# A change to a kernel

A Trainium2 kernel in Tile. Each change is traced through the code before it is run; then its result is given, and at the end why.

## The inputs

From the reference program:

~~~python
D_MODEL = 1024
BATCH = 1
SEQ = 2048
DEPTH = 1
DEC_BATCH = 8
DEC_SEQ = 8
PAST_LEN = 4096
PAGE_SIZE = 128
ATT_HEADS = 8
ATT_KV_HEADS = 2
ATT_GROUP = ATT_HEADS // ATT_KV_HEADS
ATT_HEAD_DIM = 64
ATT_WIDTH = ATT_HEADS * ATT_HEAD_DIM
KV_WIDTH = ATT_KV_HEADS * ATT_HEAD_DIM
WINDOW = 128
ATT_BLOCK = 128
ROPE_THETA = 10000.0
GLA_HEADS = 4
GLA_WIDTH = D_MODEL // 2
GLA_DV = GLA_WIDTH // GLA_HEADS
GLA_KEY_WIDTH = GLA_WIDTH // 2
GLA_DK = GLA_KEY_WIDTH // GLA_HEADS
GLA_GATE_RANK = 16
GLA_GATE_TAU = 16.0
GLA_CHUNK = 16
EPS = 1e-6
NEG = -1e30
IN_COLS = 2 * ATT_WIDTH + 2 * KV_WIDTH + 2 * GLA_KEY_WIDTH + 2 * GLA_WIDTH + GLA_GATE_RANK + 2 * D_MODEL
kernel_name = "hybrid_swa_sink_gla_parallel_adaln_step"
_drawn_inputs = setup_inputs
def setup_inputs(seed: int = 0) -> dict:
    key = jax.random.key(seed)
    ks = jax.random.split(key, 24)
    f32 = jnp.float32
    win = min(WINDOW, PAST_LEN)
    def nrm(k, shape, s=1.0):
        return jax.random.normal(k, shape, f32) * s
    return {
        'x_prompt': nrm(ks[0], (BATCH, SEQ, D_MODEL)),
        'x_sample': nrm(ks[1], (DEC_BATCH, DEC_SEQ, D_MODEL)),
        'cache_win_k': nrm(ks[2], (DEPTH, DEC_BATCH, win, ATT_KV_HEADS, ATT_HEAD_DIM)),
        'cache_win_v': nrm(ks[3], (DEPTH, DEC_BATCH, win, ATT_KV_HEADS, ATT_HEAD_DIM)),
        'state_gla': nrm(ks[4], (DEPTH, DEC_BATCH, GLA_HEADS, GLA_DK, GLA_DV)),
        'c_prompt': nrm(ks[5], (BATCH, D_MODEL)),
        'c_sample': nrm(ks[6], (DEC_BATCH, D_MODEL)),
        'norm_g': 1.0 + nrm(ks[7], (DEPTH, D_MODEL), 0.02),
        'w_ada': nrm(ks[8], (DEPTH, D_MODEL, 3 * D_MODEL), D_MODEL ** -0.5),
        'b_ada': nrm(ks[9], (DEPTH, 3 * D_MODEL), 0.02),
        'w_in': nrm(ks[10], (DEPTH, D_MODEL, IN_COLS), D_MODEL ** -0.5),
        'q_norm_g': 1.0 + nrm(ks[11], (DEPTH, ATT_HEAD_DIM), 0.02),
        'k_norm_g': 1.0 + nrm(ks[12], (DEPTH, ATT_HEAD_DIM), 0.02),
        'attn_sinks': nrm(ks[13], (DEPTH, ATT_HEADS), 0.5),
        'w_gla_gate': nrm(ks[14], (DEPTH, GLA_GATE_RANK, GLA_KEY_WIDTH), GLA_GATE_RANK ** -0.5),
        'b_gla_gate': nrm(ks[15], (DEPTH, GLA_KEY_WIDTH), 0.02),
        'gla_norm_g': 1.0 + nrm(ks[16], (DEPTH, GLA_DV), 0.02),
        'w_branch_att': nrm(ks[17], (DEPTH, ATT_WIDTH, D_MODEL), ATT_WIDTH ** -0.5),
        'w_branch_gla': nrm(ks[18], (DEPTH, GLA_WIDTH, D_MODEL), GLA_WIDTH ** -0.5),
        'w_out': nrm(ks[19], (DEPTH, D_MODEL, D_MODEL), D_MODEL ** -0.5),
    }
def setup_inputs(seed=0):
    import zlib
    import numpy as np
    out = dict(_drawn_inputs(seed))
    spreads = {}
    factors = {'q_norm_g': 200.0,
     'k_norm_g': 26.575,
     'attn_sinks': 200.0,
     'b_gla_gate': 4.985,
     'gla_norm_g': 61.586}
    for name, (base, spread) in spreads.items():
        noise = np.random.default_rng([zlib.crc32(name.encode()), seed]).standard_normal(out[name].shape)
        drawn = base * np.exp(spread * noise) if base else spread * noise
        out[name] = __import__('jax').numpy.asarray(drawn.astype(out[name].dtype))
    for name, factor in factors.items():
        out[name] = (out[name] * factor).astype(out[name].dtype)
    return out
~~~

## The kernel

This version passes the check below. Parts that the changes do not touch are left out, as marked.

~~~python
from contextlib import ExitStack, nullcontext
import numpy as np
import concourse.bass as bass
import concourse.tile as tile
from concourse import mybir
F32 = mybir.dt.float32
F32R = mybir.dt.float32r
I32 = mybir.dt.int32
AF = mybir.ActivationFunctionType
ALU = mybir.AluOpType
AX = mybir.AxisListType
PSUM = bass.MemoryType.PSUM
DRAM = bass.MemoryType.DRAM
P = 128
D = 1024
NC = 8
NPT = 16
ST = 64
EPS = 1e-6
NEG = -1e30
NB = 576
NQK = 640
NA1 = 784
SEG = {m: n for n, m in enumerate((2, 4, 8, 16, 32, 64, 128))}
def f(ap):
    return ap.bitcast(F32)
# ... lines 27 to 32 left out
def sample_view(t):
    return t.rearrange("p a d t -> p (a d t)")[:, :2 * NC * ST].rearrange("p (d a t) -> p d (a t)", d=NC, a=2)
def sample_product(nc, out, x, w, rows, cs):
    for r in rows:
        for b in range(2):
            nc.tensor.matmul(out, x[:, r], w[b][:, r, cs], start=(r == rows[0] and b == 0),
                             stop=(r == rows[-1] and b == 1))
def sample_sum(nc, dst, ps):
    nc.scalar.copy(dst, ps[ST:2 * ST])
    nc.vector.tensor_tensor(dst, ps[:ST], dst, op=ALU.add)
# ... lines 43 to 54 left out
    nc.scalar.activation(e, c, AF.Exp, scale=-1.0)
# ... lines 56 to 66 left out
    ps = pp.tile([P, 512], F32, tag="pt", name=name)
# ... lines 68 to 92 left out
            ps = pp.tile([P, 2, 9], F32, tag="pt", name=f"modT{d}")
# ... lines 94 to 99 left out
def rstd_small(k, pool, ssq, T, n, name, tag, bufs=4):
# ... lines 101 to 106 left out
def phase_a1(k, cp, dp):
    tc, nc, I, O = k.tc, k.nc, k.i, k.o
    k.h_dram = {}
    k.oa_dram = {}
    with ExitStack() as es:
        wp = es.enter_context(tc.tile_pool(name="a1w", bufs=1))
        hp = es.enter_context(tc.tile_pool(name="a1h", bufs=2))
        xp = es.enter_context(tc.tile_pool(name="a1x", bufs=2))
        rp = es.enter_context(tc.tile_pool(name="a1r", bufs=2))
        ps_d = es.enter_context(tc.tile_pool(name="a1pd", bufs=2, space=PSUM))
        ps_s = es.enter_context(tc.tile_pool(name="a1ps", bufs=3, space=PSUM))
        ps_o = es.enter_context(tc.tile_pool(name="a1po", bufs=1, space=PSUM))
        ps_t = es.enter_context(tc.tile_pool(name="a1pt", bufs=2, space=PSUM))
        whi = wp.tile([P, NC, NA1], F32R, tag="whi", name="whi")
        wlo = wp.tile([P, NC, NA1], F32R, tag="wlo", name="wlo")
        cw = es.enter_context(tc.tile_pool(name="a1c", bufs=1))
        ctx = {}
        def load(i):
            T = P if i < NPT else ST
            c = ctx[i] = {"T": T}
            c["x"] = xp.tile([P, D], F32, tag="x", name=f"x{i}", bufs=2)
            c["h"] = xp.tile([P, NC, P], F32, tag="h", name=f"h{i}", bufs=4)
            nc.sync.dma_start(c["x"][:T], I["x_prompt"][i * P:(i + 1) * P, :] if i < NPT else I["x_sample"])
            if i not in early:
                nc.sync.dma_start(c["h"][:, :, :T], I["xT_prompt"][i] if i < NPT else I["xT_sample"])
            c["trig"] = rp.tile([P, 2, 64], F32, tag="trig", name=f"trig{i}", bufs=4)
            nc.sync.dma_start(c["trig"], I["trig"][:, i])
        early = k.order1[:3]
        with tc.tile_pool(name="a1m", bufs=1) as mp:
# ... lines 136 to 138 left out
        sp = es.enter_context(tc.tile_pool(name="a1s", bufs=2, reuse_waits="tile"))
# ... lines 140 to 161 left out
                    pt = ps_o.tile([P, 4, P], F32, tag="po", name=f"pt{i}_{g}")
# ... lines 163 to 171 left out
                pt = ps_t.tile([P, 1, 512], F32, tag="pt", name=f"pt{i}")
# ... lines 173 to 182 left out
            hs = hp.tile([P, 2, NC, P], F32R, tag="hs", name=f"hs{i}")
# ... lines 184 to 205 left out
            raw = rp.tile([P, NA1], F32, tag="raw", name=f"raw{i}")
# ... lines 207 to 222 left out
            raw = rp.tile([P, NA1], F32, tag="raw", name=f"raw{i}")
            for lo, hi in ((0, 512), (512, NA1)):
                pd = ps_d.tile([P, 512], F32, tag="pd", name=f"pd{i}_{lo}")[:, :hi - lo]
# ... lines 226 to 231 left out
            sq = rp.tile([P, NQK], F32, tag="sq", name=f"sq{i}", bufs=1)
            nc.scalar.activation(sq[:T], raw[:T, 0:NQK], AF.Square)
            ss = sp.tile([P, 10], F32, tag="ss", name=f"ss{i}")
# ... lines 235 to 269 left out
            nm = sp.tile([P, n], F32, tag="nm", name=f"nm{i}")
            es_ = sp.tile([P, n], F32, tag="es", name=f"es{i}")
# ... lines 272 to 330 left out
            po = ps_o.tile([P, 4, P], F32, tag="po", name=f"po{i}")
# ... lines 332 to 334 left out
                    pt = ps_t.tile([P, 4, P], F32, tag="pt", name=f"pp{i}_{n}_{g}")
# ... lines 336 to 343 left out
            oT = sp.tile([P, 4, P], F32, tag="oT", name=f"oT{i}")
# ... lines 345 to 348 left out
        def attn_sample():
            c = ctx[NPT]
            q, kk, v, T = c["q"], c["k"], c["v"], ST
# ... lines 352 to 356 left out
            pq = ps_t.tile([P, 4, P], F32, tag="pt", name="spq")
# ... lines 358 to 373 left out
            for g in range(2):
                pt = ps_t.tile([P, 4, P], F32, tag="pt", name=f"spk{g}")
# ... lines 376 to 378 left out
            pt = ps_t.tile([P, 4, P], F32, tag="pt", name="spkn")
# ... lines 380 to 399 left out
            pt = ps_t.tile([P, 4, P], F32, tag="pt", name="spp0")
# ... lines 401 to 403 left out
            pt = ps_t.tile([P, 4, P], F32, tag="pt", name="spp1")
# ... lines 405 to 407 left out
            po = ps_o.tile([P, 4, P], F32, tag="po", name="spo")
            for kv in range(2):
                rows = slice(kv * 64, kv * 64 + 64)
# ... lines 411 to 417 left out
            oT = sp.tile([P, 4, ST], F32, tag="oT", name="soT")
            nc.scalar.copy(oT, po[:, :, :ST])
            od = dp.tile([P, 4, ST], F32, tag="od_s", name="od_s")
# ... lines 421 to 433 left out
        for fn in (front, dense):
            for i in early:
                fn(i)
        pipeline(tc, k.order1, ((front, 1, 40), (gate, 5, 0), (load, 0, 0), (a, 5, 0), (dense, 2, 120), (b, 6, 0), (rope, 3, 0)), skip=(load, front, dense))
def pipeline(tc, items, stages, skip=()):
    for n in range(len(items) + max(lag for _, lag, _ in stages)):
        for fn, lag, later in stages:
            if (3 if fn in skip else 0) <= n - lag < len(items):
                with tc.high_priority(offset=-later) if later else nullcontext():
                    fn(items[n - lag])
class G:
    def __init__(self, key, T, m0, C):
# ... lines 446 to 519 stand in the diff
            nc.vector.scalar_tensor_tensor(la, pz, 0.0, az, op0=ALU.min, op1=ALU.subtract)
            c["la"] = la
        def sums(i):
            c = ctx[i]
            T, g, la = c["T"], c["g"], c["la"]
            R = sp.tile([P, g.L + 1, 2, T], F32, tag="R", name=f"R{i}")
            K = sp.tile([P, g.L, 2, T], F32, tag="X", name=f"X{i}")
            flat = lambda ap: ap.rearrange("p j t -> p (j t)")
            nc.gpsimd.memset(K[:, :, 1, T - 1:], 0.0)
            for l, m in enumerate(g.ms[:-1] + [g.C]):
                z = seg[:, SEG[m], :2 * T]
                nc.vector.tensor_tensor_scan(flat(R[:, l]), z, flat(la), 0.0, ALU.mult, ALU.add)
                nc.vector.tensor_tensor_scan(flat(K[:, l])[:, 0:2 * T - 1][:, ::-1], flat(la)[:, 1:][:, ::-1],
                                             z[:, 1:][:, ::-1], 0.0, ALU.add, ALU.mult)
            nc.scalar.activation(R[:, :g.L], R[:, :g.L], AF.Exp, scale=1 / 16)
# ... lines 535 to 609 stand in the diff
        def levels(i):
# ... lines 611 to 617 stand in the diff
                    for j in range(2):
                        nc.tensor.matmul(pl[:T, l - l0, 2 * j:2 * j + 2, :H],
                                         Kl[:, l, j, :] if l < L - 1 else c["kT"][:, j, :T], Q[:, j, l],
                                         start=True, stop=True)
                for l in range(l0, min(L, l0 + 2)):
                    m = g.ms[l]
                    n = H // m
                    nc.vector.copy_predicated(
                        AT[:T].rearrange("p h (n s m) -> p h n s m", s=2, m=m)[:, :, :, 1, :],
                        g.mask[:T, l, :].rearrange("p (n m) -> p n m", m=m).unsqueeze(1).to_broadcast((T, 4, n, m)),
# ... lines 628 to 648 stand in the diff
                    for j in range(2):
                        nc.vector.scalar_tensor_tensor(S[:, j], st["S"][:, j], dec[:, j, 0], pS[:, j],
                                                       op0=ALU.mult, op1=ALU.add)
                st["S"] = S
                if i == NPT - 1:
# ... lines 654 to 677 stand in the diff
                    nc.gpsimd.tensor_tensor(S0[:, j], S0[:, j], dec[:, j].to_broadcast((P, 8, P)), op=ALU.mult)
                for b in range(0, 8, 2):
                    pS = ps_l.tile([P, 2, 2, P], F32, tag="l", name=f"g_ss{b}")
                    for u in range(2):
                        for h in range(4):
                            j, r = h // 2, slice(h % 2 * 64, h % 2 * 64 + 64)
                            nc.tensor.matmul(pS[r, j, u, :], km[:, b + u, h * 64:h * 64 + 64], v[:T, h * P:(h + 1) * P],
                                             start=True, stop=True, skip_group_check=True)
                    nc.vector.tensor_tensor(S0[:, :, b:b + 2], S0[:, :, b:b + 2], pS, op=ALU.add)
# ... lines 687 to 694 stand in the diff
            for h in range(4):
                nc.vector.tensor_scalar(dv[:T, h], dv[:T, h], rs[:T, h:h + 1], 1.0, op0=ALU.mult, op1=ALU.mult)
        def store(i):
            c = ctx[i]
            T, dv = c["T"], c["dv"]
# ... lines 700 to 718 stand in the diff
            raw = rp.tile([P, NC, 256], F32, tag="raw", name="r" + name)
            nc.sync.dma_start(raw, src)
            wp = wps[k.units % 3]
            e = nc.vector if k.units < 2 else nc.gpsimd
            k.units += 1
            hi = wp.tile([P, NC, 256], F32R, tag="hi", name="h" + name)
            lo = wp.tile([P, NC, 256], F32R, tag="lo", name="l" + name)
# ... lines 726 to 801 stand in the diff
                gates = {}
                for key, r0, r1 in (("p", 0, P), ("s", P, 192)):
                    if key == "p" or NPT in tl:
                        gates[key] = sp.tile([r1 - r0, 256], F32, tag="gate" + key, name=f"gate{key}{bi}_{e}")
                        nc.sync.dma_start(gates[key], k.gates[r0:r1, cs])
                for t, o0, T in zip(tl, offs, sizes):
                    src = I["x_prompt"][t * P:(t + 1) * P, cs] if t < NPT else I["x_sample"][:, cs]
# ... lines 809 to 825 stand in the diff
                    nc.sync.dma_start(dst, y[:T])
def gate_rows(k, sp, pp, dp):
    nc, I = k.nc, k.i
    k.gates = dp.tile([192, D], F32, tag="gates", name="gates")
    sel = sp.tile([P, 192], F32, tag="sel", name="sel", bufs=1)
    nc.sync.dma_start(sel, I["sel"])
    for n in range(2):
        cs = slice(n * 512, n * 512 + 512)
# ... lines 834 to 840 left out
        for c0, c1 in ((0, P), (P, 192)):
            pg = pp.tile([P, 512], F32, tag="pt", name=f"gb{n}_{c0}")
            nc.tensor.matmul(pg[:c1 - c0], sel[:, c0:c1], m, start=True, stop=True)
            gt = sp.tile([P, 512], F32, tag="oT", name=f"gate{n}_{c0}")
            nc.scalar.copy(gt[:c1 - c0], pg[:c1 - c0])
            nc.sync.dma_start(k.gates[c0:c1, cs], gt[:c1 - c0])
def build(tc, ins, outs):
    k = K(tc, ins, outs)
    nc = tc.nc
    k.order1, k.order2 = list(range(NPT)), list(range(NPT))
    k.order1.insert(13, NPT)
    k.order2.insert(14, NPT)
    with ExitStack() as es:
        cp = es.enter_context(tc.tile_pool(name="cp", bufs=1))
        dp = es.enter_context(tc.tile_pool(name="dp", bufs=1, space=DRAM))
        k.lr = cp.tile([P, 17, 17], F32, tag="lr", name="lr")
# ... lines 857 to 865 stand in the diff
    0.04216964915394783, 0.03162277862429619, 0.0237137358635664, 0.017782794311642647, 0.01333521492779255,
    0.009999999776482582, 0.007498942315578461, 0.005623413249850273, 0.0042169648222625256, 0.003162277862429619,
    0.0023713738191872835, 0.0017782794311642647, 0.0013335214462131262, 0.0010000000474974513,
    0.0007498941849917173, 0.000562341301701963, 0.00042169648804701865, 0.0003162277862429619,
# ... lines 870 to 879 left out
def prepare(inp):
# ... lines 881 to 897 left out
    a["b_adaT"] = c(x["b_ada"][0][:2048].reshape(2, NC, P).transpose(2, 0, 1))
    a["b_gate"] = c(x["b_ada"][0][2048:].reshape(1, D))
    a["norm_gT"] = c(x["norm_g"][0].reshape(NC, P).T)
    w = x["w_in"][0]
# ... lines 902 to 913 stand in the diff
    a["w_b"] = c(units(np.concatenate([x["w_branch_att"][0][perm], x["w_branch_gla"][0]], 0)))
    a["w_o"] = c(units(x["w_out"][0]))
    part = np.arange(P) % 32
    a["sel9"] = (part[:, None] == np.arange(9)[None]).astype(np.float32)
    row = np.concatenate([np.zeros(P, int), 1 + np.arange(64) // 8])
    a["sel"] = (part[:, None] == row[None]).astype(np.float32)
# ... lines 920 to 925 stand in the diff
    pos = np.concatenate([np.arange(2048), 4096 + np.arange(64) % 8, np.zeros(64)]).astype(np.float32)
    ang = (pos[:, None] * inv[None, :]).astype(np.float32)
    co, si = np.cos(ang), np.sin(ang)
    tr = np.stack([np.concatenate([co, co], 1), np.concatenate([-si, si], 1)], 1)
# ... lines 930 to 942 left out
    bl, gg, tt = r // 32, (r // 8) % 4, r % 8
# ... lines 944 to 975 left out
~~~

## The check

Each version is built for the chip and then run in the instruction-level simulator with its race detector on. The run must end, and the outputs must be finite and agree with the reference within bounds. A version can fail by a data race, a semaphore race, a deadlock, NaN or inf, wrong values, a read of memory that it has not written, or a refusal by the build. The simulator fills memory that was never written with NaN and refuses most reads of bytes that still belong to an earlier tile. Tile gives a tile its slot at its first write; tiles of one tag take their slots in the order in which the code first writes them, while other ready work may be reordered; a deadlock over slots is found when the kernel is built. The race detector takes semaphore waits and drains, with what follows from them, as order. Queue order serves between TensorE's matmuls and transposes, except in the row-tile case below; on another engine it does not order a compute instruction's write after an earlier compute instruction's read, whatever the distance. It also counts as data races, when nothing orders them, two engines on one PSUM bank and 32-partition quadrant, reads included; two matmuls from different row tiles of one tiling mode into one bank and quadrant; and two Pool instructions in which different Q7 cores both read or both write the same 16 partitions, the cores being counted from each operand's start partition. A wait on an engine's compute instruction covers its earlier compute instructions. Most reads of SBUF or PSUM bytes last written under another tensor's name are refused, padding included.

## Change 1, to the kernel above

~~~diff
--- before.py
+++ after.py
@@ -446,74 +446,81 @@
         self.key, self.T, self.H, self.C = key, T, T // 2, C
         self.ms = [m0 >> n for n in range(m0.bit_length())]
         self.L = len(self.ms)
-def phase_a2(k, cp, dp):
+def block_of(k, bi):
+    tl = k.blocks[bi]
+    sizes = [P if t < NPT else ST for t in tl]
+    N = sum(sizes)
+    offs = [int(o) for o in np.cumsum([0] + sizes)]
+    ns = 1 if N <= 512 else 2
+    return tl, sizes, offs, N, [(u * N // ns, (u + 1) * N // ns) for u in range(ns)]
+def product(nc, ps, spl, w, cs, rows, x, xr):
+    for n0, r in enumerate(rows):
+        for n, (a, b) in enumerate(((0, 0), (0, 1), (1, 0))):
+            for u, (s0, s1) in enumerate(spl):
+                nc.tensor.matmul(ps[u][:, :s1 - s0], w[a][:, r, cs:cs + P], x[:, b, xr[n0], s0:s1],
+                                 start=(n0 == 0 and n == 0), stop=(n0 == len(rows) - 1 and n == 2))
+def phase_gla(k, dp):
     tc, nc, I, O = k.tc, k.nc, k.i, k.o
     k.og_dram = {}
+    k.zm_dram = {}
+    nb = len(k.blocks)
     with ExitStack() as es:
-        wp = es.enter_context(tc.tile_pool(name="a2w", bufs=1, reuse_waits="tile"))
-        ps = lambda name, bufs: es.enter_context(tc.tile_pool(name=name, bufs=bufs, space=PSUM, reuse_waits="tile"))
-        ps_d, ps_z, ps_e, ps_t, ps_o, ps_l = ps("a2pd", 2), ps("a2pz", 1), ps("a2pe", 1), ps("a2pt", 1), ps("a2po", 1), ps("a2pl", 2)
-        whi = wp.tile([P, NC, 1024], F32R, tag="whi", name="w2hi")
-        wlo = wp.tile([P, NC, 1024], F32R, tag="wlo", name="w2lo")
-        wg = wp.tile([17, 256], F32, tag="wg", name="wg")
+        tp = lambda name, bufs, **kw: es.enter_context(tc.tile_pool(name=name, bufs=bufs, reuse_waits="tile", **kw))
+        wp, rp, hp = tp("gdw", 3), tp("gdr", 1), tp("gdh", 1)
+        qp, vp, ep, gw = tp("gdq", 2), tp("gdv", 7), tp("gde", 3), tp("gdg", 1)
+        sp = tp("gds", 1)
+        ps_d, ps_z, ps_t, ps_o, ps_l = (tp("gp" + n, m, space=PSUM) for n, m in (("d", 3), ("z", 1), ("t", 1), ("o", 1), ("l", 2)))
+        split = {}
+        def unit(bi, key, src):
+            w = wp.tile([P, 2, NC, 256], F32R, tag="w", name=f"w{bi}_{key}")
+            if bi == 0:
+                raw = rp.tile([P, NC, 256], F32, tag="raw", name=f"r_{key}")
+                nc.sync.dma_start(raw, src)
+                nc.scalar.copy(w[:, 0], raw)
+                nc.vector.tensor_tensor(w[:, 1], raw, f(w[:, 0]), op=ALU.subtract)
+                split[key] = dp.tile([P, 2, NC, 256], F32R, tag="sw_" + key, name="sw_" + key)
+                nc.sync.dma_start(f(split[key]), f(w))
+            else:
+                nc.sync.dma_start(f(w), f(split[key]))
+            return w[:, 0], w[:, 1]
+        wg = gw.tile([17, 256], F32, tag="wg", name="wg")
         nc.sync.dma_start(wg, I["w_gate"])
+        gg = gw.tile([P, 1], F32, tag="gg", name="gg")
+        nc.sync.dma_start(gg, I["gla_gT"])
+        seg = gw.tile([P, 7, 2 * P], F32, tag="seg", name="seg")
+        nc.sync.dma_start(seg, I["seg"])
+        head2 = gw.tile([P, 2], F32, tag="head2", name="head2")
+        nc.sync.dma_start(head2, I["head2"])
         def buffers(g):
             T, key = g.T, g.key
             g.mask = gw.tile([P, g.L, g.H], I32, tag="mask" + key, name="mask" + key)
             nc.sync.dma_start(g.mask[:T], I["mask" + key])
-            g.nb = 2 if T == P else 1
-            g.AT, g.Q, g.QB = [], [], []
-            for u in range(g.nb):
-                at = cw.tile([P, 4, T], F32, tag=f"AT{key}{u}", name=f"AT{key}{u}")
-                nc.gpsimd.memset(at, 0.0)
-                q = cw.tile([P, 2, g.L, 2, g.H], F32, tag=f"Q{key}{u}", name=f"Q{key}{u}")
-                nc.gpsimd.memset(q, 0.0)
-                if T == P:
-                    qb = cw.tile([P, 2, 2, T], F32, tag=f"QB{u}", name=f"QB{u}")
+            g.AT = gw.tile([P, 4, T], F32, tag="AT" + key, name="AT" + key)
+            nc.gpsimd.memset(g.AT, 0.0)
+            g.Q = gw.tile([P, 2, g.L, 2, g.H], F32, tag="Q" + key, name="Q" + key)
+            nc.gpsimd.memset(g.Q, 0.0)
+            if T == P:
+                g.QB = [gw.tile([P, 2, 2, T], F32, tag=f"QB{u}", name=f"QB{u}") for u in range(2)]
+                for qb in g.QB:
                     nc.gpsimd.memset(qb, 0.0)
-                    g.QB.append(qb)
-                g.AT.append(at)
-                g.Q.append(q)
-        qp = es.enter_context(tc.tile_pool(name="a2q", bufs=2, reuse_waits="tile"))
-        hp = es.enter_context(tc.tile_pool(name="a2h", bufs=3, reuse_waits="tile"))
-        ep = es.enter_context(tc.tile_pool(name="a2e", bufs=1, reuse_waits="tile"))
-        gw = es.enter_context(tc.tile_pool(name="a2g", bufs=1, reuse_waits="tile"))
-        vp = es.enter_context(tc.tile_pool(name="a2v", bufs=2, reuse_waits="tile"))
         gp, gs = G("p", P, 64, P), G("s", ST, 4, 8)
-        for d in range(0, NC, 2):
-            w = hp.tile([P, 2, 1024], F32, tag="hs", name=f"w2_{d}", bufs=3)
-            nc.sync.dma_start(w, I["w_a2"][:, d:d + 2, :])
-            for n in range(2):
-                nc.scalar.copy(whi[:, d + n, :], w[:, n])
-                nc.gpsimd.tensor_tensor(wlo[:, d + n, :], w[:, n], f(whi[:, d + n, :]), op=ALU.subtract)
-        cw = es.enter_context(tc.tile_pool(name="a2c", bufs=1, reuse_waits="tile"))
-        gg = gw.tile([P, 1], F32, tag="gg", name="gg")
-        nc.sync.dma_start(gg, I["gla_gT"])
-        seg = ep.tile([P, 7, 2 * P], F32, tag="seg", name="seg")
-        nc.sync.dma_start(seg, I["seg"])
         buffers(gp)
         buffers(gs)
-        sp = es.enter_context(tc.tile_pool(name="a2s", bufs=2, reuse_waits="tile"))
         st = {}
-        ctx = {}
-        def load(i):
-            T = P if i < NPT else ST
-            c = ctx[i] = {"T": T, "g": gp if i < NPT else gs}
-            c["hs"] = hp.tile([P, 2, NC, P], F32R, tag="hs", name=f"g_hs{i}", bufs=3)
-            nc.sync.dma_start(f(c["hs"] if i < NPT else sample_view(c["hs"])), f(k.h_dram[i]))
+        ctx = {i: {"T": P if i < NPT else ST, "g": gp if i < NPT else gs} for i in k.order2}
         def decay(i):
             c = ctx[i]
             T = c["T"]
             pz = ps_z.tile([P, 512], F32, tag="z", name=f"g_lr{i}")
             nc.tensor.transpose(pz[:17, :T], k.lr[:T, i, :], k.ident[:T, :T])
-            lrT = vp.tile([17, P], F32, tag="lrT", name=f"lrT{i}", bufs=1)
+            lrT = sp.tile([17, P], F32, tag="lrT", name=f"lrT{i}")
             nc.scalar.copy(lrT[:, :T], pz[:17, :T])
             pz = ps_z.tile([P, 2, P], F32, tag="z", name=f"g_z{i}")
             for j in range(2):
                 nc.tensor.matmul(pz[:, j, :T], wg[:, j * P:(j + 1) * P], lrT[:, :T], start=True, stop=True)
             pz = pz[:, :, :T]
-            az = qp.tile([P, 2, T], F32, tag="az", name=f"az{i}")
-            la = qp.tile([P, 2, T], F32, tag="la", name=f"la{i}")
+            az = sp.tile([P, 2, T], F32, tag="az", name=f"az{i}")
+            la = sp.tile([P, 2, T], F32, tag="la", name=f"la{i}", bufs=2)
             nc.scalar.activation(az, pz, AF.Abs)
             nc.scalar.activation(az, az, AF.Exp, scale=-1.0)
             nc.scalar.activation(az, az, AF.Ln, bias=1.0)
@@ -535,75 +542,43 @@
             nc.scalar.activation(R[:, g.L], la, AF.Exp, scale=1 / 16)
             nc.scalar.activation(K, K, AF.Exp, scale=1 / 16)
             c.update(R=R, K=K)
-        def project(i):
-            c = ctx[i]
-            T, hs = c["T"], c["hs"]
-            pd = [ps_d.tile([P, 512], F32, tag="pd", name=f"g_pd{i}_{u}") for u in range(2)]
-            q = qp.tile([P, 256], F32, tag="q", name=f"g_q{i}")
-            kk = qp.tile([P, 256], F32, tag="k", name=f"g_k{i}")
-            v = vp.tile([P, 512], F32, tag="v", name=f"g_v{i}", bufs=3)
-            if i == NPT:
-                for u in range(2):
-                    sample_product(nc, pd[u], sample_view(hs), (whi, wlo), range(NC), slice(u * 512, u * 512 + 512))
-                sample_sum(nc, q[:T], pd[0][:, 0:256])
-                nc.gpsimd.tensor_scalar(q[:T], q[:T], 0.125, 1.0, op0=ALU.mult, op1=ALU.mult)
-                sample_sum(nc, kk[:T], pd[0][:, 256:512])
-                sample_sum(nc, v[:T], pd[1])
-            else:
-                for u in range(2):
-                    for d in range(NC):
-                        for n, (a, b) in enumerate(((0, 0), (0, 1), (1, 0))):
-                            nc.tensor.matmul(pd[u], hs[:, a, d, :], (whi, wlo)[b][:, d, u * 512:u * 512 + 512],
-                                             start=(d == 0 and n == 0), stop=(d == NC - 1 and n == 2))
-                nc.scalar.activation(q, pd[0][:, 0:256], AF.Copy, scale=0.125)
-                nc.scalar.copy(kk, pd[0][:, 256:512])
-                nc.scalar.copy(v, pd[1])
-            c.update(q=q, k=kk, v=v)
         def operands(i):
             c = ctx[i]
-            T, g, q, kk, v, R, K = c["T"], c["g"], c["q"], c["k"], c["v"], c["R"], c["K"]
+            T, g, qkT, v, R, K = c["T"], c["g"], c["qkT"], c["v"], c["R"], c["K"]
             L = g.L
-            pt = ps_t.tile([P, 512], F32, tag="t", name=f"g_t{i}")
-            for n, s in enumerate((q, kk)):
-                for j in range(2):
-                    c0 = (n * 2 + j) * P
-                    nc.tensor.transpose(pt[:, c0:c0 + T], s[:T, j * P:(j + 1) * P], k.ident[:T, :T])
-            qkT = sp.tile([P, 2, 2, P], F32, tag="qkT", name=f"qkT{i}")
-            pt4 = pt.rearrange("p (a b c) -> p a b c", a=2, b=2)
-            nc.scalar.copy(qkT[:, 1, :, :T], pt4[:, 1, :, :T])
-            nc.scalar.copy(qkT[:, 0, :, :T], pt4[:, 0, :, :T])
             Kl = sp.tile([P, L - 1, 2, T], F32, tag="K", name=f"K{i}")
-            nc.gpsimd.tensor_tensor(Kl, qkT[:, 1:2, :, :T].to_broadcast((P, L - 1, 2, T)), K[:, :L - 1], op=ALU.mult)
-            Q = g.Q[i % g.nb]
+            nc.gpsimd.tensor_tensor(Kl, qkT[:, 1:2].to_broadcast((P, L - 1, 2, T)), K[:, :L - 1], op=ALU.mult)
+            Q = g.Q
             right = lambda ap, m: ap.rearrange("p g (n s m) -> p g n s m", s=2, m=m)[:, :, :, 1, :]
             for l, m in enumerate(g.ms):
                 for j in range(2):
                     r = slice(j * 64, j * 64 + 64)
                     nc.vector.tensor_tensor(
-                        Q[r, :, l, j, :].rearrange("p g (n m) -> p g n m", m=m), right(qkT[r, 0, :, :T], m),
+                        Q[r, :, l, j, :].rearrange("p g (n m) -> p g n m", m=m), right(qkT[r, 0], m),
                         right(R[r, l if m > 1 else L], m), op=ALU.mult)
             if i < NPT:
-                qb = g.QB[i % g.nb]
                 for j in range(2):
                     r = slice(j * 64, j * 64 + 64)
-                    nc.gpsimd.tensor_tensor(qb[r, :, j, :], qkT[r, 0], R[r, L - 1], op=ALU.mult)
+                    nc.gpsimd.tensor_tensor(g.QB[i % 2][r, :, j, :], qkT[r, 0], R[r, L - 1], op=ALU.mult)
             else:
-                c["qx"] = sp.tile([P, 2, T], F32, tag="qx", name=f"qx{i}", bufs=1)
-                nc.vector.tensor_tensor(c["qx"], qkT[:, 0, :, :T], R[:, L - 1], op=ALU.mult)
+                c["qx"] = sp.tile([P, 2, T], F32, tag="qx", name=f"qx{i}")
+                nc.vector.tensor_tensor(c["qx"], qkT[:, 0], R[:, L - 1], op=ALU.mult)
             dec = sp.tile([P, 2, T // g.C, 1], F32, tag="dec", name=f"dec{i}", bufs=3)
             nc.scalar.copy(dec, R[:, L - 1].rearrange("p j (n m) -> p j n m", m=g.C)[:, :, :, g.C - 1:])
-            kdT = sp.tile([P, 2, T], F32, tag="kdT", name=f"kdT{i}", bufs=1)
-            nc.gpsimd.tensor_tensor(kdT, qkT[:, 1, :, :T], K[:, L - 1], op=ALU.mult)
-            pk = ps_e.tile([P, 2, P], F32, tag="e", name=f"g_kd{i}")
+            kdT = sp.tile([P, 2, T], F32, tag="kdT", name=f"kdT{i}")
+            nc.gpsimd.tensor_tensor(kdT, qkT[:, 1], K[:, L - 1], op=ALU.mult)
+            pr = sp.tile([P, 2, T], F32, tag="pr", name=f"pr{i}")
+            nc.gpsimd.tensor_tensor(pr, qkT[:, 0], qkT[:, 1], op=ALU.mult)
+            pk = ps_z.tile([P, 512], F32, tag="z", name=f"g_kd{i}")
             for j in range(2):
-                nc.tensor.transpose(pk[:T, j, :], kdT[:, j, :], k.ident)
-            kd = sp.tile([P, 256], F32, tag="kd", name=f"kd{i}")
-            nc.scalar.copy(kd[:T], pk[:T].rearrange("p a b -> p (a b)"))
+                nc.tensor.transpose(pk[:T, j * P:(j + 1) * P], kdT[:, j, :], k.ident)
+            for j in range(2):
+                nc.tensor.matmul(pk[:T, 256 + 2 * j:258 + 2 * j], pr[:, j, :], head2, start=True, stop=True)
+            kd = sp.tile([P, 256], F32, tag="kd", name=f"kd{i}", bufs=2)
             dg = sp.tile([P, 4], F32, tag="dg", name=f"dg{i}")
-            pr = sp.tile([P, 256], F32, tag="pr", name=f"pr{i}", bufs=1)
-            nc.gpsimd.tensor_tensor(pr[:T], q[:T], kk[:T], op=ALU.mult)
-            nc.vector.reduce_sum(dg[:T], pr[:T].rearrange("p (h d) -> p h d", h=4), axis=AX.X)
-            dv = sp.tile([P, 4, P], F32, tag="dv", name=f"dv{i}")
+            nc.scalar.copy(kd[:T], pk[:T, :256])
+            nc.scalar.copy(dg[:T], pk[:T, 256:260])
+            dv = sp.tile([P, 4, P], F32, tag="dv", name=f"dv{i}", bufs=2)
             nc.gpsimd.tensor_tensor(dv[:T], v[:T].rearrange("p (h d) -> p h d", h=4),
                                     dg[:T].unsqueeze(2).to_broadcast((T, 4, P)), op=ALU.mult)
             c.update(Kl=Kl, Q=Q, kT=qkT[:, 1], dv=dv, kd=kd, dec=dec)
@@ -611,7 +586,7 @@
             c = ctx[i]
             T, g, Kl, Q = c["T"], c["g"], c["Kl"], c["Q"]
             L, H = g.L, g.H
-            AT = c["AT"] = g.AT[i % g.nb]
+            AT = g.AT
             for l0 in range(0, L, 2):
                 pl = ps_l.tile([P, 2, 4, 64], F32, tag="l", name=f"g_l{i}_{l0}")
                 for l in range(l0, min(L, l0 + 2)):
@@ -628,21 +603,21 @@
                         pl[:T, l - l0, :, :H].rearrange("p h (n m) -> p h n m", m=m))
         def output(i):
             c = ctx[i]
-            T, g, dec, kd, v, AT, dv = c["T"], c["g"], c["dec"], c["kd"], c["v"], c["AT"], c["dv"]
+            T, g, dec, kd, v, dv = c["T"], c["g"], c["dec"], c["kd"], c["v"], c["dv"]
+            AT = g.AT
             po = ps_o.tile([P, 4, P], F32, tag="o", name=f"g_o{i}")
             if i < NPT:
                 first = "S" not in st
-                qb = g.QB[i % g.nb]
                 for h in range(4):
                     if not first:
-                        nc.tensor.matmul(po[:, h, :], qb[:, h // 2, h % 2, :], st["S"][:, h // 2, :], start=True, stop=False)
+                        nc.tensor.matmul(po[:, h, :], g.QB[i % 2][:, h // 2, h % 2, :], st["S"][:, h // 2, :], start=True, stop=False)
                     nc.tensor.matmul(po[:, h, :], AT[:, h, :], v[:, h * P:(h + 1) * P], start=first, stop=True)
                 pS = ps_t.tile([P, 2, P], F32, tag="t", name=f"g_s{i}")
                 for h in range(4):
                     j, r = h // 2, slice(h % 2 * 64, h % 2 * 64 + 64)
                     nc.tensor.matmul(pS[r, j, :], kd[:, h * 64:h * 64 + 64], v[:, h * P:(h + 1) * P],
                                      start=True, stop=True, skip_group_check=True)
-                S = sp.tile([P, 2, P], F32, tag="S", name=f"S{i}")
+                S = sp.tile([P, 2, P], F32, tag="S", name=f"S{i}", bufs=2)
                 if first:
                     nc.vector.tensor_copy(S, pS)
                 else:
@@ -654,24 +629,25 @@
                     for j in range(2):
                         nc.sync.dma_start(O["pg"][2 * j:2 * j + 2].rearrange("h k v -> (h k) v"), S[:, j])
             else:
-                S0 = hp.tile([P, 2, 8, P], F32, tag="hs", name="S0", bufs=3)
+                both = wp.tile([P, 2, 8, 256], F32, tag="w", name="S0km")
+                S0 = both[:, 0].rearrange("p b (j v) -> p j b v", j=2)
+                km = both[:ST, 1]
                 for j in range(2):
                     nc.sync.dma_start(S0[:, j], I["s0"][:, 2 * j:2 * j + 2].rearrange("b h k v -> (h k) b v"))
                 for j in range(2):
-                    qb = sp.tile([P, 2, 8, 72], F32, tag="K", name=f"sqb{j}")
-                    nc.gpsimd.memset(qb, 0.0)
+                    qb = [ep.tile([P, 8, 72], F32, tag="ev", name=f"sqb{j}_{hh}") for hh in range(2)]
                     for hh in range(2):
                         r = slice(hh * 64, hh * 64 + 64)
-                        nc.vector.tensor_copy(qb[r, hh, :, 0:8], c["qx"][r, j].rearrange("p (b t) -> p b t", b=8))
-                    qb = qb.rearrange("p h b t -> p h (b t)")
+                        nc.gpsimd.memset(qb[hh], 0.0)
+                        nc.vector.tensor_copy(qb[hh][r, :, 0:8], c["qx"][r, j].rearrange("p (b t) -> p b t", b=8))
+                    qb = [t.rearrange("p b t -> p (b t)") for t in qb]
                     for h in (2 * j, 2 * j + 1):
                         nc.tensor.matmul(po[:T, h, :], AT[:T, h, :], v[:T, h * P:(h + 1) * P], start=True, stop=False)
                         for b in range(8):
-                            nc.tensor.matmul(po[:T, h, :], qb[:, h % 2, b * 64:b * 64 + 64], S0[:, j, b, :],
+                            nc.tensor.matmul(po[:T, h, :], qb[h % 2][:, b * 64:b * 64 + 64], S0[:, j, b, :],
                                              start=False, stop=(b == 7))
-                bm = sp.tile([ST, 8], F32, tag="bm", name="bm", bufs=1)
+                bm = sp.tile([ST, 8], F32, tag="bm", name="bm")
                 nc.sync.dma_start(bm, I["bmask"])
-                km = hp.tile([ST, 8, 256], F32, tag="hs", name="km", bufs=3)
                 nc.gpsimd.tensor_tensor(km, kd[:T].unsqueeze(1).to_broadcast((T, 8, 256)),
                                         bm.unsqueeze(2).to_broadcast((T, 8, 256)), op=ALU.mult)
                 for j in range(2):
@@ -687,8 +663,8 @@
                 for j in range(2):
                     nc.sync.dma_start(O["sg"][:, 2 * j:2 * j + 2].rearrange("b h k v -> (h k) b v"), S0[:, j])
             nc.vector.tensor_tensor(dv[:T], po[:T], dv[:T], op=ALU.add)
-            sq = sp.tile([P, P], F32, tag="sq", name=f"g_sq{i}", bufs=1)
-            ss = sp.tile([P, 4], F32, tag="ss", name=f"g_ssq{i}")
+            sq = sp.tile([P, P], F32, tag="sq", name=f"g_sq{i}")
+            ss = sp.tile([P, 4], F32, tag="ss", name=f"g_ssq{i}", bufs=2)
             for h in range(4):
                 nc.scalar.activation(sq[:T], dv[:T, h], AF.Square, accum_out=ss[:T, h:h + 1])
             rs = rstd_small(k, sp, ss, T, P, f"g_rs{i}", "rs")
@@ -700,19 +676,82 @@
             pt = ps_t.tile([P, 4, P], F32, tag="t", name=f"g_ot{i}")
             for h in range(4):
                 nc.tensor.transpose(pt[:, h, :T], dv[:T, h], k.ident[:T, :T])
-            oT = sp.tile([P, 4, P], F32, tag="oT", name=f"g_oT{i}", bufs=1)
+            oT = sp.tile([P, 4, P], F32, tag="oT", name=f"g_oT{i}")
             nc.scalar.activation(oT[:, :, :T], pt[:, :, :T], AF.Copy, scale=gg[:, 0:1])
             od = dp.tile([P, 4, T], F32, tag=f"og{i}", name=f"og{i}")
             nc.sync.dma_start(od, oT[:, :, :T])
             k.og_dram[i] = od
-        pipeline(tc, k.order2, ((store, 5, 0), (output, 4, 0), (levels, 3, 0), (load, 0, 0), (operands, 2, 0), (decay, 0, 0), (sums, 1, 0), (project, 1, 60)))
-def phase_de(k, blocks):
+        lags = ((store, 5), (output, 4), (levels, 3), (operands, 2), (decay, 0), (sums, 1))
+        steps = iter(range(len(k.order2) + 5))
+        def step():
+            n = next(steps, None)
+            for fn, lag in lags if n is not None else ():
+                if 0 <= n - lag < len(k.order2):
+                    fn(k.order2[n - lag])
+        R8 = list(range(NC))
+        def psum(name, spl):
+            return [ps_d.tile([P, 512], F32, tag="ps", name=f"{name}_{u}") for u in range(len(spl))]
+        for bi in range(nb):
+            tl, sizes, offs, N, spl = block_of(k, bi)
+            h = hp.tile([P, 2, NC, NB], F32R, tag="h", name=f"d_h{bi}")
+            for t, o0, T in zip(tl, offs, sizes):
+                for u in range(2):
+                    hd = k.h_dram[t][:, u] if t < NPT else k.h_dram[t][:, :, u * T:u * T + T]
+                    nc.sync.dma_start(f(h[:, u, :, o0:o0 + T]), f(hd))
+            if bi == 0:
+                step()
+                step()
+            qk = qp.tile([P, 2, 2, NB], F32, tag="qk", name=f"qk{bi}")
+            for n in range(2):
+                w = unit(bi, f"g{n}", I["w_g"][n])
+                for j in range(2):
+                    ps = psum(f"g{bi}_{n}{j}", spl)
+                    product(nc, ps, spl, w, j * P, R8, h, R8)
+                    for u, (s0, s1) in enumerate(spl):
+                        nc.scalar.activation(qk[:, n, j, s0:s1], ps[u][:, :s1 - s0], AF.Copy, scale=(0.125, 1.0)[n])
+            v = [vp.tile([P, 512], F32, tag="v", name=f"g_v{t}") for t in tl]
+            if NPT in tl:
+                hs = hp.tile([P, NC, 2 * ST], F32R, tag="hs", name="g_hs")
+                nc.sync.dma_start(f(hs), f(k.h_dram[NPT]))
+            for n in range(2):
+                w = unit(bi, f"g{2 + n}", I["w_g"][2 + n])
+                for t, o0, vt in zip(tl, offs, v):
+                    ps = ps_d.tile([P, 512], F32, tag="ps", name=f"v{t}_{n}")[:, :256]
+                    cs = slice(n * 256, n * 256 + 256)
+                    if t < NPT:
+                        for d in R8:
+                            for m, (a, b) in enumerate(((0, 0), (0, 1), (1, 0))):
+                                nc.tensor.matmul(ps, h[:, a, d, o0:o0 + P], w[b][:, d, :], start=(d == 0 and m == 0),
+                                                 stop=(d == NC - 1 and m == 2))
+                        nc.scalar.copy(vt[:, cs], ps)
+                    else:
+                        sample_product(nc, ps, hs, w, R8, slice(0, 256))
+                        sample_sum(nc, vt[:ST, cs], ps)
+            for t, o0, T, vt in zip(tl, offs, sizes, v):
+                ctx[t].update(qkT=qk[:, :, :, o0:o0 + T], v=vt)
+            at = (0, 6, 12, 18) if bi < nb - 1 else (0, 4, 8, 11, 14, 17, 20, 22)
+            zm = k.zm_dram[bi] = dp.tile([24, P, N], F32, tag=f"zm{bi}", name=f"zm{bi}")
+            for n in range(24):
+                if n in at:
+                    step()
+                if n % 2 == 0:
+                    key, src = (f"z{n // 2}", I["w_z"][n // 2]) if n < 8 else (f"m{n // 2 - 4}", I["w_m"][n // 2 - 4])
+                    w = unit(bi, key, src)
+                ps = psum(f"zm{bi}_{n}", spl)
+                product(nc, ps, spl, w, n % 2 * P, R8, h, R8)
+                ev = ep.tile([P, NB], F32, tag="ev", name=f"ev{bi}_{n}")
+                for u, (s0, s1) in enumerate(spl):
+                    nc.scalar.copy(ev[:, s0:s1], ps[u][:, :s1 - s0])
+                nc.sync.dma_start(zm[n], ev[:, :N])
+        for _ in range(6):
+            step()
+def phase_out(k):
     tc, nc, I, O = k.tc, k.nc, k.i, k.o
     with ExitStack() as es:
         tp = lambda name, bufs, **kw: es.enter_context(tc.tile_pool(name=name, bufs=bufs, reuse_waits="tile", **kw))
-        hp, rp, sp = tp("deh", 1), tp("der", 2), tp("des", 2)
+        rp, sp = tp("der", 2), tp("des", 2)
         wps = [tp(f"dew{n}", 1) for n in range(3)]
-        bp, s2 = tp("deb", 1), tp("det", 2)
+        op, mp_ = tp("deo", 1), tp("dem", 1)
         pse, psl = tp("depa", 3, space=PSUM), tp("depb", 5, space=PSUM)
         k.units = 0
         def unit(name, src):
@@ -726,76 +765,54 @@
             nc.scalar.copy(hi, raw)
             e.tensor_tensor(lo, raw, f(hi), op=ALU.subtract)
             return hi, lo
-        for bi, tl in enumerate(blocks):
-            sizes = [P if t < NPT else ST for t in tl]
-            N = sum(sizes)
-            offs = np.cumsum([0] + sizes)
-            ns = 1 if N <= 512 else 2
-            spl = [(u * N // ns, (u + 1) * N // ns) for u in range(ns)]
-            h = hp.tile([P, 2, NC, NB], F32R, tag="h", name=f"d_h{bi}")
-            o = bp.tile([P, 2, NC, NB], F32R, tag="o", name=f"d_o{bi}")
-            m = bp.tile([P, 2 * NC * NB], F32R, tag="m", name=f"d_m{bi}")
+        def split(hi, lo, src):
+            nc.scalar.copy(hi, src)
+            nc.vector.tensor_tensor(lo, src, f(hi), op=ALU.subtract)
+        for bi in range(len(k.blocks)):
+            tl, sizes, offs, N, spl = block_of(k, bi)
+            zm = k.zm_dram[bi]
+            o = op.tile([P, 2, NC, NB], F32R, tag="o", name=f"d_o{bi}")
+            m = mp_.tile([P, 2 * NC * NB], F32R, tag="m", name=f"d_m{bi}")
             np_ = N if NPT not in tl else N - ST
             mp = m[:, :2 * NC * np_].rearrange("p (a d t) -> p a d t", a=2, d=NC)
             ms = m[:, 2 * NC * np_:2 * NC * N].rearrange("p (d a t) -> p d a t", a=2, d=NC)
-            def product(name, pp, w, cs, rows, x, xr):
-                ps = [pp.tile([P, 512], F32, tag="ps", name=f"{name}_{u}") for u in range(ns)]
-                for n0, r in enumerate(rows):
-                    for n, (a, b) in enumerate(((0, 0), (0, 1), (1, 0))):
-                        for u, (s0, s1) in enumerate(spl):
-                            nc.tensor.matmul(ps[u][:, :s1 - s0], w[a][:, r, cs:cs + P], x[:, b, xr[n0], s0:s1],
-                                             start=(n0 == 0 and n == 0), stop=(n0 == len(rows) - 1 and n == 2))
-                return ps
-            def split(hi, lo, src):
-                nc.scalar.copy(hi, src)
-                nc.vector.tensor_tensor(lo, src, f(hi), op=ALU.subtract)
-            R8 = list(range(8))
-            for zu in range(4):
-                w = unit(f"z{bi}_{zu}", I["w_z"][zu])
-                if zu == 0:
-                    for t, o0, T in zip(tl, offs, sizes):
-                        for u in range(2):
-                            hd = k.h_dram[t][:, u] if t < NPT else k.h_dram[t][:, :, u * T:u * T + T]
-                            nc.sync.dma_start(f(h[:, u, :, o0:o0 + T]), f(hd))
-                for c in range(2):
-                    zc = zu * 2 + c
-                    od = k.oa_dram if zc < 4 else k.og_dram
-                    orw = sp.tile([P, NB + 32], F32, tag="orw", name=f"orw{bi}_{zc}", bufs=3)
-                    for t, o0, T in zip(tl, offs, sizes):
-                        nc.sync.dma_start(orw[:, o0:o0 + T], od[t][:, zc % 4])
-                    ps = product(f"z{bi}_{zc}", pse, w, c * P, R8, h, R8)
-                    for u, (s0, s1) in enumerate(spl):
-                        n = s1 - s0
-                        sg = sp.tile([P, 512], F32, tag="sg", name=f"sg{bi}_{zc}_{u}")
-                        nc.scalar.activation(sg[:, :n], ps[u][:, :n], AF.Sigmoid)
-                        nc.vector.tensor_tensor(sg[:, :n], ps[u][:, :n], sg[:, :n], op=ALU.mult)
-                        nc.vector.tensor_tensor(sg[:, :n], sg[:, :n], orw[:, s0:s1], op=ALU.mult)
-                        split(o[:, 0, zc, s0:s1], o[:, 1, zc, s0:s1], sg[:, :n])
-            for dj2 in range(4):
-                for c in range(2):
-                    dj = dj2 * 2 + c
-                    wm = unit(f"m{bi}_{dj}", I["w_m"][dj])
-                    pa = product(f"ma{bi}_{dj}", pse, wm, 0, R8, h, R8)
-                    pg = product(f"mg{bi}_{dj}", pse, wm, P, R8, h, R8)
-                    sa, sg = [], []
-                    for src, dst, nm in ((pa, sa, "sa"), (pg, sg, "sgg")):
-                        for u, (s0, s1) in enumerate(spl):
-                            t = s2.tile([P, 512], F32, tag=nm, name=f"{nm}{bi}_{dj}_{u}")
-                            nc.scalar.activation(t[:, :s1 - s0], src[u][:, :s1 - s0], AF.Sigmoid)
-                            dst.append(t)
-                    if c == 0:
-                        wb = unit(f"b{bi}_{dj2}", I["w_b"][dj2])
-                    qa = product(f"qa{bi}_{dj}", psl, wb, c * P, [0, 1, 2, 3], o, [0, 1, 2, 3])
-                    qg = product(f"qg{bi}_{dj}", psl, wb, c * P, [4, 5, 6, 7], o, [4, 5, 6, 7])
-                    for u, (s0, s1) in enumerate(spl):
-                        n = s1 - s0
-                        nc.vector.tensor_tensor(sa[u][:, :n], qa[u][:, :n], sa[u][:, :n], op=ALU.mult)
-                        nc.vector.tensor_tensor(sg[u][:, :n], qg[u][:, :n], sg[u][:, :n], op=ALU.mult)
-                        nc.vector.tensor_tensor(sa[u][:, :n], sa[u][:, :n], sg[u][:, :n], op=ALU.add)
-                        e = min(s1, np_)
-                        split(mp[:, 0, dj, s0:e], mp[:, 1, dj, s0:e], sa[u][:, :e - s0])
-                        if s1 > np_:
-                            split(ms[:, dj, 0], ms[:, dj, 1], sa[u][:, np_ - s0:n])
+            for zc in range(8):
+                od = k.oa_dram if zc < 4 else k.og_dram
+                z = sp.tile([P, NB], F32, tag="z", name=f"z{bi}_{zc}", bufs=3)
+                nc.sync.dma_start(z[:, :N], zm[zc])
+                orw = sp.tile([P, NB], F32, tag="orw", name=f"orw{bi}_{zc}", bufs=3)
+                for t, o0, T in zip(tl, offs, sizes):
+                    nc.sync.dma_start(orw[:, o0:o0 + T], od[t][:, zc % 4])
+                sg = sp.tile([P, NB], F32, tag="sg", name=f"sg{bi}_{zc}")
+                nc.scalar.activation(sg[:, :N], z[:, :N], AF.Sigmoid)
+                nc.vector.tensor_tensor(z[:, :N], z[:, :N], orw[:, :N], op=ALU.mult)
+                nc.vector.tensor_tensor(sg[:, :N], sg[:, :N], z[:, :N], op=ALU.mult)
+                split(o[:, 0, zc, :N], o[:, 1, zc, :N], sg[:, :N])
+            for dj in range(8):
+                gates = []
+                for s in range(2):
+                    t = sp.tile([P, NB], F32, tag=f"s{s}", name=f"s{s}_{bi}_{dj}")
+                    nc.sync.dma_start(t[:, :N], zm[8 + 2 * dj + s])
+                    nc.scalar.activation(t[:, :N], t[:, :N], AF.Sigmoid)
+                    gates.append(t)
+                if dj % 2 == 0:
+                    wb = unit(f"b{bi}_{dj // 2}", I["w_b"][dj // 2])
+                sums = []
+                for s in range(2):
+                    ps = [psl.tile([P, 512], F32, tag="ps", name=f"q{s}{bi}_{dj}_{u}") for u in range(len(spl))]
+                    rows = list(range(4 * s, 4 * s + 4))
+                    product(nc, ps, spl, wb, dj % 2 * P, rows, o, rows)
+                    sums.append(ps)
+                for u, (s0, s1) in enumerate(spl):
+                    n = s1 - s0
+                    sa, sg = gates[0][:, s0:s1], gates[1][:, s0:s1]
+                    nc.vector.tensor_tensor(sa, sums[0][u][:, :n], sa, op=ALU.mult)
+                    nc.vector.tensor_tensor(sg, sums[1][u][:, :n], sg, op=ALU.mult)
+                    nc.vector.tensor_tensor(sa, sa, sg, op=ALU.add)
+                    e = min(s1, np_)
+                    split(mp[:, 0, dj, s0:e], mp[:, 1, dj, s0:e], sa[:, :e - s0])
+                    if s1 > np_:
+                        split(ms[:, dj, 0], ms[:, dj, 1], sa[:, np_ - s0:n])
             for e in range(4):
                 w = unit(f"e{bi}_{e}", I["w_o"][e])
                 cs = slice(e * 256, e * 256 + 256)
@@ -809,17 +826,17 @@
                     dst = O["yp"][t * P:(t + 1) * P, cs] if t < NPT else O["ys"][:, cs]
                     x = sp.tile([P, 256], F32, tag="x", name=f"d_x{t}_{e}", bufs=3)
                     nc.sync.dma_start(x[:T], src)
-                    ps = (pse, psl)[t % 2].tile([P, 512], F32, tag="ps", name=f"e{t}_{e}")
+                    ps = pse.tile([P, 512], F32, tag="ps", name=f"e{t}_{e}")
                     gt = gates["p" if t < NPT else "s"]
                     y = sp.tile([P, 256], F32, tag="y", name=f"d_y{t}_{e}", bufs=3)
                     if t < NPT:
-                        for r in R8:
+                        for r in range(NC):
                             for n, (a, b) in enumerate(((0, 0), (0, 1), (1, 0))):
                                 nc.tensor.matmul(ps[:, :256], mp[:, a, r, o0:o0 + T], w[b][:, r, :],
                                                  start=(r == 0 and n == 0), stop=(r == 7 and n == 2))
                         nc.vector.tensor_tensor(y, ps[:, :256], gt, op=ALU.mult)
                     else:
-                        sample_product(nc, ps[:, :256], ms.rearrange("p d a t -> p d (a t)"), w, R8, slice(0, 256))
+                        sample_product(nc, ps[:, :256], ms.rearrange("p d a t -> p d (a t)"), w, list(range(NC)), slice(0, 256))
                         sample_sum(nc, y[:T], ps[:, :256])
                         nc.vector.tensor_tensor(y[:T], y[:T], gt[:T], op=ALU.mult)
                     nc.vector.tensor_tensor(y[:T], y[:T], x[:T], op=ALU.add)
@@ -857,9 +874,10 @@
         nc.gpsimd.memset(k.lr, 1.0)
         nc.scalar.preload_act_table_set("natural_log_exp_and_others")
         prologue(k, cp)
+        k.blocks = [[0, 1, 2, 3], [4, 5, 6, 7], [8, 9, 10, 11], [12, 13, 14, 15, NPT]]
         phase_a1(k, cp, dp)
-        phase_a2(k, cp, dp)
-        phase_de(k, [[0, 1, 2, 3], [4, 5, 6, 7], [8, 9, 10, 11], [12, 13, 14, 15, NPT]])
+        phase_gla(k, dp)
+        phase_out(k)
 INV_FREQ = [
     1.0, 0.7498942017555237, 0.5623413324356079, 0.4216965138912201, 0.3162277638912201, 0.23713736236095428,
     0.17782793939113617, 0.1333521455526352, 0.10000000149011612, 0.07498941570520401, 0.05623412877321243,
@@ -902,12 +920,12 @@
     o = np.cumsum([0, 512, 128, 128, 512, 256, 256, 512, 16, 512, 1024, 1024])
     s = {n: w[:, o[j]:o[j + 1]] for j, n in enumerate(["q", "k", "v", "za", "qg", "kg", "vg", "lr", "zg", "ma", "mg"])}
     rows = lambda m: m.reshape(-1, P, m.shape[1]).transpose(1, 0, 2)
+    units = lambda m: m.reshape(NC, P, -1, 256).transpose(2, 1, 0, 3)
     a["w_a1"] = c(rows(np.concatenate([s["q"], s["k"], s["v"], s["lr"]], 1)))
-    a["w_a2"] = c(rows(np.concatenate([s["qg"], s["kg"], s["vg"]], 1)))
+    a["w_g"] = c(units(np.concatenate([s["qg"], s["kg"], s["vg"]], 1)))
     a["w_gate"] = c(np.concatenate([x["w_gla_gate"][0], x["b_gla_gate"]], 0))
     a["gla_gT"] = c(x["gla_norm_g"][0].reshape(P, 1))
     perm = np.arange(512).reshape(2, 4, 64).transpose(1, 0, 2).reshape(512)
-    units = lambda m: m.reshape(NC, P, -1, 256).transpose(2, 1, 0, 3)
     a["w_z"] = c(units(np.concatenate([s["za"][:, perm], s["zg"]], 1)))
     mag = np.stack([s["ma"].reshape(D, 8, P), s["mg"].reshape(D, 8, P)], 2).reshape(D, 2048)
     a["w_m"] = c(units(mag))
@@ -920,6 +938,7 @@
     a["sel"][9] = 1
     a["maskp"], a["masks"] = _masks(P, 64), _masks(64, 4)
     a["seg"] = c(np.broadcast_to(np.stack([np.arange(2 * P) % m > 0 for m in SEG]), (P, 7, 2 * P)).astype(np.float32))
+    a["head2"] = (np.arange(P)[:, None] // 64 == np.arange(2)[None]).astype(np.float32)
     a["bmask"] = (np.arange(64)[:, None] // 8 == np.arange(8)[None]).astype(np.float32)
     a["ident"] = np.eye(P, dtype=np.float32)
     inv = np.array(INV_FREQ, np.float32)
~~~

### Trace

1. Hunks in order.
   - `block_of`, `product`: helpers giving tile lists, offsets and 512- or 288-wide splits.
   - `phase_gla` set-up: new pools, `unit` with DRAM tiles `sw_*`, constants including `head2`, single `g.AT`/`g.Q`, two `g.QB`.
   - `decay`: `lrT`, `az`, `la` move to `sp`.
   - `project` goes; `operands` reads `qkT` slices of `qk`, and the diagonal `dg` comes from PE.
   - `levels`, `output`: buffer names; `S0km` takes tag `w`, `sqb` takes tag `ev`.
   - The driver: `step()` calls between block products, and `zm` in DRAM.
   - `phase_out`: z and gate values are read back from `zm`.
   - `build` and `prepare`: `k.blocks`, `w_g`, `head2`.

2. PSUM. `phase_gla` has d 3, z 1, t 1, o 1, l 2, which is 8 banks. `phase_out` has 3 + 5 = 8. The widest split is 512 fp32, one bank. For block 3, N = 576 gives (0,288) and (288,576), each in its own tile. This closes.

3. SBUF per partition in `phase_gla`, in bytes.
   - `w` 3 × 16384 = 49152; `raw` 8192; `h` 36864; `hs` 4096; `qk` 2 × 9216 = 18432; `v` 7 × 2048 = 14336; `ev` 3 × 2304 = 6912. Sum 137984.
   - `gw`: 1024 + 32 + 7168 + 32 + 1792 + 384 + 2048 + 1024 + 7168 + 1536 + 4096 = 26304.
   - `sp`: R 8192, X 7168, K 6144, dv 4096, la, kd, S and oT 2048 each, az, kdT and pr 1024 each, lrT, qx and sq 512 each, small ones about 450. About 38850.
   - Total about 203100 against the about 208 KiB that the Trainium skill's SBUF page gives as usable. About 9700 remain for `cp`, which holds `k.lr` (1156), the identity and the prologue's results. The prologue lines are left out. The old phase sums to about 201600 the same way, so growth is under 2 KiB. No overflow is shown.
   - `phase_out`: 16384 + 49152 + 73728 + about 37900, well below.

4. Does each `step` find its block's operands? `order2` is 0..13, NPT, 14, 15. Two steps run early (n = 0, 1: `decay` 0 and 1, `sums` 0). Block 0 then runs n = 2..5, so `operands` for indices 0..3; block 1 runs n = 6..9 for indices 4..7; block 2 runs n = 10..13 for 8..11; block 3 runs n = 14..21 for 12..16, then the tail. `ctx[t].update(qkT=..., v=vt)` precedes each group. 2 + 12 + 8 = 22 = 17 + 5, so all are used and the last six calls return None.

5. Slots of `v` (7). When block 1 writes four, step 5 has issued `output` of index 1, so 2 and 3 are live: 6. Block 2 is alike. At block 3, `output` has reached index 9, so 10 and 11 live plus five gives exactly 7. `qk` (2): block 2 needs block 0's slot, last read as `kT` by `levels(3)` at n = 6, in block 1. Block 3 needs `levels(7)` at n = 10, in block 2. Both lie earlier.

6. Single-buffer tags. Within a step the order is store, output, levels, operands, decay, sums. `levels(i)` precedes `operands(i+1)`, so Q and K are read first. `output(i)` precedes `levels(i+1)`, so AT is safe. R and X are read by `operands(i)` before `sums(i+1)`. `la` has two, which lets `decay(i+1)` go ahead of `sums(i)`. `QB[i % 2]` is written again by `operands(i+2)`, after `output(i)`.

7. Can `dv` with two slots deadlock? At step i+4 `operands(i+2)` wants a third while `store(i)` comes one step later. `store(i)` needs `output(i)`, the `t` slot and `oT`. The `t` order is `store(i-1)`, `output(i)`, then `store(i)`, with nothing from `operands(i+2)` between. Other ready work may go ahead, so `store(i)` frees the slot. The new single `dg` adds: `dg(i+1)` waits on `dv(i)`, which waits on `store(i-2)`, the first call of that same step, and `store` takes no `z` slot. There is no cycle.

8. Tag `w` with `S0km`. Step 18 holds `output(NPT)` and comes at n = 14 of block 3, before that unit. The order is units of n = 10, 12, `S0km`, unit 14. `S0km` waits on the n = 8 unit's products, which are already issued. Its release needs only `output(NPT)`. Four `sqb` tiles follow ev 13 in three slots; the fourth waits for `sqb0_0`, freed by the j = 0 matmuls, which stand before it. This closes.

9. `S0km` contents. `S0 = both[:, 0].rearrange("p b (j v) -> p j b v", j=2)` and `km = both[:ST, 1]` are disjoint halves. S0 is filled by the two DMAs and km by the Pool product before the matmuls. Each `sqb` is memset in full, then 64 rows are written; `b * 64 + (8b + t)` equals `b * 72 + t`, so sample b lands at output rows 8b..8b+7. The other head's rows stay zero.

10. The diagonal. `pr` is q times k by channel; `head2[p, c] = (p // 64 == c)`, so `pk[:, 256 + 2j + c]` sums head 2j + c. q already carries 0.125 from the eviction scale. Do the later start flags harm the transposes in that bank? Per the Trainium skill's PSUM page, `first_mm` clears bits and not data, and nothing accumulates here. ScalarE copies columns 0:256 and 256:260, both written.

11. Pool reads: is `pr` racing with `g.QB[...][r]`, whose second operand starts at partition 64? `kdT` makes the same full read of `qkT`, and Tile generates the semaphores. No printed line drops one, though the builder's exact waits are not visible.

12. Weights and h. `unit` writes hi and lo, stores `f(w)` to `sw_*` in block 0, and later blocks load the same name. Keys z0..z3 and m0..m7 match n // 2. The sample's `hs` is [P, 8, 128], the shape formerly loaded through `sample_view`. `sample_product` fills 128 rows, and `sample_sum` folds them into `vt[:ST, cs]`.

13. `phase_out`. `zm[zc]` for z, `zm[8 + 2*dj + s]` for the pair inside unit dj, columns 0 and 128: matching. `ev[:, :N]` is fully written before its DMA, and `z[:, :N]`, `orw[:, :N]` likewise. `sg` becomes sigmoid(z)·z·orw. For u = 1 in block 3, e = 512 and `sa[:, 224:288]` gives the 64 sample columns.

14. No step leads to a failure. The riskiest access is the reused `w` slot as `S0km`, closed by its place before unit 14 in code order. The space margin rests partly on left-out `cp` lines. The forecast is that the version passes.

Verdict before the run: it passes the check (chance of passing: 77 in 100).

### Result

The version passed the check. It also gave the right result on a Trainium2 chip.

## Why change 1 passed

A near version deadlocked:

~~~text
DeadlockException: Deadlock detected!
Tile sqb0_10699 (needed by I-10700, InstMemset from kernel.py::638) is waiting for a slot of tag 'K' of pool 'gds' (bufs=1); all of that tag's slots are held by K14_10467.
Tile g_ss4_10768 (needed by I-10769, InstMatmult from kernel.py::659) is waiting for a slot of tag 'l' of pool 'gpl' (bufs=2); all of that tag's slots are held by g_ss0_10748, g_ss2_10758.
Tile dv15_10862 (needed by I-10863, InstTensorTensor from kernel.py::581) is waiting for a slot of tag 'dv' of pool 'gds' (bufs=2); all of that tag's slots are held by dv14_10500, dv16_10215.
[cut]
~~~

From that version to this one (the hunks that bear on the fault; 4 others are left out):

~~~diff
--- before.py
+++ after.py
@@ -635,14 +636,14 @@
                     nc.sync.dma_start(S0[:, j], I["s0"][:, 2 * j:2 * j + 2].rearrange("b h k v -> (h k) b v"))
                 for j in range(2):
-                    qb = sp.tile([P, 2, 8, 72], F32, tag="K", name=f"sqb{j}")
-                    nc.gpsimd.memset(qb, 0.0)
+                    qb = [ep.tile([P, 8, 72], F32, tag="ev", name=f"sqb{j}_{hh}") for hh in range(2)]
                     for hh in range(2):
                         r = slice(hh * 64, hh * 64 + 64)
-                        nc.vector.tensor_copy(qb[r, hh, :, 0:8], c["qx"][r, j].rearrange("p (b t) -> p b t", b=8))
-                    qb = qb.rearrange("p h b t -> p h (b t)")
+                        nc.gpsimd.memset(qb[hh], 0.0)
+                        nc.vector.tensor_copy(qb[hh][r, :, 0:8], c["qx"][r, j].rearrange("p (b t) -> p b t", b=8))
+                    qb = [t.rearrange("p b t -> p (b t)") for t in qb]
                     for h in (2 * j, 2 * j + 1):
                         nc.tensor.matmul(po[:T, h, :], AT[:T, h, :], v[:T, h * P:(h + 1) * P], start=True, stop=False)
                         for b in range(8):
-                            nc.tensor.matmul(po[:T, h, :], qb[:, h % 2, b * 64:b * 64 + 64], S0[:, j, b, :],
+                            nc.tensor.matmul(po[:T, h, :], qb[h % 2][:, b * 64:b * 64 + 64], S0[:, j, b, :],
                                              start=False, stop=(b == 7))
                 bm = sp.tile([ST, 8], F32, tag="bm", name="bm")
~~~

The place most likely to break is the sample's `output` call. At step n = 18 the code calls `store(13)`, `output(NPT)`, `levels(14)`, `operands(15)`, while `K14`, written at n = 17 by `operands(14)`, still waits for `levels(14)` to read it.

The near version drew `sqb0` from tag `K` of `gds`, bufs=1; the message says that slot is held by `K14_10467`. `levels(14)` must first take tag `l` slots, after all four `g_ss` tiles, because tiles of one tag are first written in code order. The message has `g_ss4_10768` waiting on `g_ss0_10748` and `g_ss2_10758`. By the code, `g_ss0` is released by the add into `S0`, which must follow the `qb` matmuls that read `S0`, and those need `sqb0`. That closes the cycle. `dv15_10862` waits downstream: `dv16` leaves with `store(NPT)`, a step later.

The passing version takes `qb = [ep.tile([P, 8, 72], F32, tag="ev", ...)`. Tag `ev` has three slots, last used for n = 11, 12 and 13, each freed by its copy to `zm`. The fourth `sqb` waits only for `sqb0_0`, freed by the h = 0 matmuls just before it. Nothing there waits for `levels(14)`. The rule comes from the code and the message.

The trace in hindsight. The forecast was right. Step 8 decided it: it counted the four `sqb` tiles in three `ev` slots and found the release of the first before the fourth. It did not test tag `l`, where `g_ss0` to `g_ss6` stand ahead of `g_l14_0`, so the cycle that the move avoids was left unnamed; the last step put `S0km` first instead. Step 3 rested on left-out `cp` lines and step 11 on waits that are not visible. The pass settles that the space fits and that the Pool reads of `qkT` raised no race in the checker. It also settles that `dv` with two slots builds without a cycle, as step 7 argued. The right result on the chip is a separate observation.

To carry over. When a temporary borrows a single-slot tag in a pipelined kernel, check whether the slot's current holder is read only by a later call, and whether that call's other tags queue behind tiles that depend on the temporary.
